# A change to a kernel

A Trainium2 kernel in raw Bass. Each change is traced through the code before it is run; then its result is given, and at the end why.

## The inputs

From the reference program:

~~~python
D_MODEL = 1024
BATCH = 1
SEQ = 256
DEPTH = 2
CHUNK = 64
PLE_DIM = 256
N_A = DEPTH // 2
N_B = DEPTH - N_A
POOL_WINDOWS = (2, 4, 8, 16)
N_POOL_GROUPS = len(POOL_WINDOWS)
POOL_GROUP_DIM = D_MODEL // N_POOL_GROUPS
POOL_WMAX = max(POOL_WINDOWS)
SB_HEADS = 16
SB_HEAD_DIM = D_MODEL // SB_HEADS
SB_SCALE = SB_HEAD_DIM ** -0.5
Q_BLOCK = 128
EPS = 1e-6
MLA_HEADS = 8
MLA_NOPE = 64
MLA_ROPE = 32
MLA_V = 64
MLA_QK = MLA_NOPE + MLA_ROPE
MLA_Q_RANK = 256
MLA_KV_RANK = 128
ROPE_THETA = 10000.0
MOBA_HEADS = 8
MOBA_HEAD_DIM = 64
MOBA_W = MOBA_HEADS * MOBA_HEAD_DIM
MOBA_BLOCK = 256
MOBA_TOPK = 3
MOBA_Q_CHUNK = 16
S5_GROUP = 16
S5_GROUPS = D_MODEL // S5_GROUP
S5_STATE = 64
S5_CHUNK = 128
DT_MIN = 1e-3
DT_MAX = 1e-1
D_FF = 4 * D_MODEL
N_EVEN = (DEPTH + 1) // 2
N_ODD = DEPTH // 2
IN_SIZES = [MLA_Q_RANK, MLA_KV_RANK, MLA_ROPE, MOBA_W, MOBA_W, MOBA_W]
IN_COLS = sum(IN_SIZES)
IN_SPLITS = [int(v) for v in np.cumsum(IN_SIZES)[:-1]]
def setup_inputs(seed=0):
    out = dict(first_inputs(seed))
    for name, value in second_inputs(seed + 1).items():
        if name != "x":
            out[name + "_2"] = value
    return out
def setup_inputs(seed=0):
    import zlib
    import numpy as np
    out = dict(_drawn_inputs(seed))
    spreads = {}
    factors = {'a_norm': 2.715,
     'a_scale': 3.822,
     'kv_norm': 5.144,
     'k_norm': 8.0,
     'b_norm': 5.034,
     'b_q_norm': 8.0,
     'mix_norm_g_2': 6.69,
     'g_cq_2': 8.0,
     'g_ckv_2': 8.0,
     'g_qn_mla_2': 8.0,
     'g_kn_mla_2': 8.0,
     'g_qn_moba_2': 8.0,
     'g_kn_moba_2': 8.0,
     'lam_re_2': 64.0,
     'lam_im_2': 34.816,
     'log_dt_2': 39.88,
     'b_re_2': 46.808,
     'b_im_2': 50.288,
     'c_re_2': 48.664,
     'c_im_2': 51.8,
     'ffn_norm_g_2': 8.0}
    for name, (base, spread) in spreads.items():
        noise = np.random.default_rng([zlib.crc32(name.encode()), seed]).standard_normal(out[name].shape)
        drawn = base * np.exp(spread * noise) if base else spread * noise
        out[name] = __import__('jax').numpy.asarray(drawn.astype(out[name].dtype))
    for name, factor in factors.items():
        out[name] = (out[name] * factor).astype(out[name].dtype)
    return out
~~~

## The kernel

This version passes the check below. Parts that the changes do not touch are left out, as marked.

~~~python
from contextlib import ExitStack
import concourse.bass as bass
from concourse import mybir
F32 = mybir.dt.float32
BF16 = mybir.dt.bfloat16
F32R = mybir.dt.float32r
ALU = mybir.AluOpType
ACT = mybir.ActivationFunctionType
AX_X = mybir.AxisListType.X
P = 128
S, D = 256, 1024
NT = S // P
KC = D // P
# ... lines 14 to 18 left out
NH = 16
HD = 64
MH, MQK, MNOPE, MROPE = 8, 96, 64, 32
G, GI, GP = 64, 16, 64
GH, GQ = 2, 32
L = 8
NC = S // L
# ... lines 26 to 28 left out
QS = (0, 2, 1, 3)
OUT_PIECES = ((0, 0, 512), (0, 512, 1024), (1, 0, 512), (1, 512, 1024))
IN_MLP, TURNS_IN_MLP = FC - 2, FC - 3
FS = tuple(2 * QS[m % 4] + m // 4 for m in range(FC))
UG_BLOCKS = (0, 2, 1, 3)
# ... lines 34 to 40 stand in the diff
WARM, HOLD = 9, 5
KEEP = (0, 3, 12, 5)
SPLIT = ("u", "za", "a_out", "gate0", "k", "v", "q", "zb", "b_out", "gate1", "wc", "wq", "wk", "wv", "w_o",
         "val", "gate", "f1", "f2")
VEC_ROWS = {"a_norm": 8, "a_scale": 8, "kv_norm": 8, "b_norm": 8, "mix0": 8, "ffn0": 8, "mix1": 8, "ffn1": 8,
# ... lines 46 to 72 left out
    half = MROPE // 2
# ... lines 74 to 85 left out
class Units:
    def __init__(self):
        self.at, self.bank, self.before, self.by, self.count = {}, [], [], [], []
        self.last, self.turn, self.banks, self.high = {}, 0, list(range(8)), {}
    def add(self, name, freed_by, bank=None):
        if freed_by == "av":
            self.high[name] = len(self.high) + 1
            freed_by = "v"
        if bank is None:
            bank = self.banks[self.turn % len(self.banks)]
            self.turn += 1
        q = len(self.bank)
        assert name not in self.at, name
        self.at[name] = q
        self.bank.append(bank)
        self.before.append(self.last.get(bank))
        self.by.append(freed_by)
        self.count.append(self.by.count(freed_by))
        self.last[bank] = q
    def done(self, name):
        return self.at[name] + 1
    def emptied(self, name):
        return self.count[self.at[name]]
# ... lines 109 to 112 left out
def gemm(u, stage, blocks, freed_by):
    for nb in range(blocks):
        for t in range(NT):
            u.add((stage, nb, t), freed_by)
def turned(u, stage, n=4):
    for k in range(n):
        u.add(("T", stage, k), "va"[k % 2])
def turned_in_two(u, stage, units=range(4)):
    for k in units:
        u.add(("T", stage, k), "av")
def rolled(u, stage, following, freed_by):
    for nb in range(2):
        if nb:
            turned_in_two(u, following, (0, 1))
        for t in range(NT):
            u.add((stage, nb, t), freed_by)
    if following[0] != "ffn":
        turned_in_two(u, following, (2, 3))
def plan():
# ... lines 132 to 140 left out
    gemm(u, "mixed", 2, "v")
    for nb in range(2):
        for t in range(NT):
            u.add(("ple0", nb, t), "a")
        if nb == 0:
            turned_in_two(u, "mixed")
# ... lines 147 to 181 stand in the diff
    u.add(("T", "c", 1), "v")
    gemm(u, "wq", 1, "a")
    gemm(u, "uq", 2, "a")
    gemm(u, "ukv", 2, "a")
    gemm(u, "wk", 1, "a")
# ... lines 187 to 190 left out
    u.banks, u.turn = [4, 5, 6, 7], 0
# ... lines 192 to 205 left out
    u.banks, u.turn = list(range(8)), 0
# ... lines 207 to 244 left out
    u.banks, u.turn = [4, 5, 6, 7], 2
# ... lines 246 to 267 left out
    u.banks, u.turn = list(range(8)), 4
def loads(w):
# ... lines 270 to 272 left out
    a_in, a_out, w_kv, b_in, b_out = w["a_w_in"][0], w["a_w_out"][0], w["w_kv"], w["b_w_in"][0], w["b_w_out"][0]
    def add(name, parts, reader):
        out.append((name, parts, reader))
    def two(name, a, base, unit):
        for nb in range(2):
# ... lines 278 to 285 left out
    for nb in range(2):
# ... lines 287 to 301 left out
    for half in range(2):
# ... lines 303 to 316 left out
def program(nc, w, out):
# ... lines 318 to 321 left out
    done = u.done
# ... lines 323 to 328 left out
        for half in range(2 if name in order or name[0] == "readout" else 1):
# ... lines 330 to 336 left out
    with ExitStack() as ctx:
        def sb(name, shape, dt=F32):
            return ctx.enter_context(nc.sbuf_tensor(name, shape, dt))
        def sem(name):
            return ctx.enter_context(nc.semaphore(name))
        bank_all = ctx.enter_context(nc.psum_tensor("bank", [P, 8 * 512], F32))
# ... lines 343 to 357 stand in the diff
        whi = sb("whi", [P, PARTS, BLK // 2], F32R)
        wlo = sb("wlo", [P, PARTS, BLK // 2], F32R)
        spare = nc.alloc_sbuf_tensor_at("spare", [P, 2, PARTS, BLK // 2], F32, offset=split_at)
        sig = sb("sig", [P, 2, 512])
        pT = sb("pT", [P, 2, 2, S])
        tneg_r = nc.alloc_sbuf_tensor_at("tneg_r", [P, P], F32R, offset=nc.sbuf_base)
# ... lines 364 to 367 left out
        allneg = sb("allneg", [P, P])
# ... lines 369 to 413 left out
        ple_landed, lam_landed = sem("ple_landed"), sem("lam_landed")
        high_made, low_made, high_turned, inv_ready, gelu_high, relu_ready, first_used, exps_ready = (
# ... lines 416 to 418 left out
        sp_high, sp_low = sem("sp_high"), sem("sp_low")
        diag_ready, z_ready, abs_ready, oz_high, oz_ready = (
            sem(n) for n in ("diag_ready", "z_ready", "abs_ready", "oz_high", "oz_ready"))
# ... lines 422 to 434 left out
        def weights(name, k, n, at=0):
            return ring[:, slot[name], at:at + k * n].rearrange("p (k n) -> p k n", k=k)
        def tok(at, n=D):
            return work[:, at:at + NT * n].rearrange("p (t n) -> p t n", t=NT)
        def bank(name):
            return ps[u.bank[u.at[name]]]
        def bank_pair(stage, c):
            at = 512 * u.bank[u.at[stage, 2 * c]]
            return bank_all[:, at:at + 1024].rearrange("p (b n) -> p b n", b=2)[:, :, 0:384]
        ident, tneg = const("ident"), const("tneg")
        q_tok, k_tok, v_tok, z_tok = (tok(2048 * n) for n in range(4))
        u_tok = q_tok
        zT = work[:, 6144:8192].rearrange("p (c s) -> p c s", c=KC)
        oz = h[:, :, :].rearrange("p t n -> p (t n)").rearrange("p (c s) -> p c s", c=KC)
        diag, neg_rows = sig[:, 0, 0:S].rearrange("p (t n) -> p t n", t=NT), sig[:, 1, 0:S]
        p_tok = work[:, 8192:9216].rearrange("p (l t n) -> p l t n", l=2, t=NT)
        pl_tok = (aux[:, 0:2048].rearrange("p (t n) -> p t n", t=NT), q_tok)
        pools = aux[:, 2048:2048 + NPOOL].rearrange("p (g n) -> p g n", g=4)
# ... lines 453 to 459 stand in the diff
        pooledT = work[:, 2048:4096].rearrange("p (c s) -> p c s", c=KC)
        cT = aux[:, 3200:3968].rearrange("p (c s) -> p c s", c=3)
        turned_qk = {"moba": (sig[:, :, :].rearrange("p b (c s) -> p (b c) s", s=S),
                              pT[:, :, :, :].rearrange("p l c s -> p (l c) s")), "mla": (qT, kT)}
        ropes = aux[:, 2048:3072].rearrange("p (n t h c) -> p n t h c", n=4, t=NT, h=MH)
        probs = aux[:, 3200:4352].rearrange("p (b n) -> p b n", b=3)
# ... lines 466 to 498 left out
        def _(sp):
            def toep_in(part, pairs=(0, 1)):
# ... lines 501 to 507 left out
                for pair in pairs:
                    for s in range(4):
                        rows = bass.AP(tensor=w["scratch_taps"].tensor, ap=[[1024, GI], [64, L], [1, 512]],
                                       offset=((2 * part + pair) * P + 32 * s) * 1024 + 64)
                        if part or pair:
                            sp.wait_ge(toep_landed[s], 16 * (2 * part + pair))
                        sp.dma_start(spare[:, pair, toep_slot[part], 512 * s:512 * s + 512], rows)\
                            .then_inc(toep_landed[s], 16)
            first = blocks[0][1][0][1]
            sp.dma_start(x[:, :, 0:512], w["x"].rearrange("b (t p) n -> p (b t) n", p=P)[:, :, 0:512])\
                .then_inc(x_half_landed[0], 16)
            for kk in range(4):
                sp.dma_start(ring[:, 0, 512 * kk:512 * kk + 512], first[:, kk]).then_inc(piece_landed[kk], 16)
# ... lines 521 to 528 left out
            def ple_in(l):
                sp.dma_start(ple_rows[:, :, :], w["ple_w"][l].rearrange("(k p) n -> p k n", p=P)).then_inc(ple_landed, 16)
            for n, (name, parts, _) in enumerate(blocks):
# ... lines 532 to 535 left out
                if name == ("k", 0):
                    sp.wait_ge(pe_done, done(("ple0", 1, 1)))
                    ple_in(1)
                if name == ("readout", 1):
# ... lines 540 to 542 left out
                    for t in range(NT):
                        for nb in range(2):
                            sp.wait_ge(dve_emptied, u.emptied(("acc", 0, 2 * t + nb)))
# ... lines 546 to 550 left out
                if name in order:
                    (_, src), = parts
                    k, width = src.shape[1] // 2, src.shape[2]
                    for half in range(2):
                        if n >= RING:
# ... lines 556 to 559 left out
                            else:
                                sp.wait_ge(pe_done, done(reader))
# ... lines 562 to 564 left out
                        if n == 2 and half == 0:
                            sp.dma_start(cst[:, P:], w["tables"][:, P:]).then_inc(tables_landed, 16)
                            sp.dma_start(aux[:, 2048:2048 + NPOOL], w["pools"]).then_inc(pools_landed, 16)
# ... lines 568 to 571 left out
                if n >= RING:
# ... lines 573 to 575 left out
                    else:
                        sp.wait_ge(pe_done, done(reader))
                if name[0] == "readout":
                    for b in range(2):
                        sp.wait_ge(readout_stored[b], 32 * (name[1] + 1))
                    for q, (at, src) in enumerate(parts):
# ... lines 582 to 586 left out
                        if name[1] and q == 1:
                            sp.wait_ge(pe_done, done(("inject", 3)))
# ... lines 589 to 594 left out
                for at, src in parts:
                    rows, cols = src.shape[0], src.shape[1] * (src.shape[2] if len(src.shape) > 2 else 1)
# ... lines 597 to 601 left out
            for k, (t, c0, c1) in enumerate(OUT_PIECES):
                sp.wait_ge(dve_emptied, u.emptied(("acc", 1, k)))
# ... lines 604 to 606 left out
        def _(pe):
            def begin(name):
                before = u.before[u.at[name]]
                if before is not None and u.by[before] == "a":
                    pe.wait_ge(act_emptied, u.count[before])
                elif before is not None:
                    pe.wait_ge(dve_emptied, u.count[before])
                return bank(name)
            def emptied(name):
                if u.by[u.at[name]] == "a":
                    pe.wait_ge(act_emptied, u.emptied(name))
                else:
                    pe.wait_ge(dve_emptied, u.emptied(name))
            def weights_here(name, first=False):
                pe.wait_ge(block_landed[slot[name]][0], landed[name, 0] - (16 if first else 0))
                if name[0] == "readout":
                    pe.wait_ge(block_landed[slot[name]][1], landed[name, 1] - (16 if first else 0))
            def turn(stage, src, units=range(4), width=P, chunks=8, ready=None):
                for k in units:
                    b = begin(("T", stage, k))
                    if ready:
                        ready(k)
                    for cc in range(2):
                        c = 2 * k + cc
                        if c < chunks:
                            for t in range(NT):
                                last = pe.transpose(b[0:width, cc * S + t * P:cc * S + t * P + P],
                                                    src[:, t, c * width:(c + 1) * width], ident)
                    last.then_inc(pe_done, 1)
            def three(bank_cols, parts, at, w_high, w_low, first, last):
                high, low = parts
                pe.matmul(bank_cols, high[:, at[0], at[1]], w_high, start=first, stop=False)
                pe.matmul(bank_cols, high[:, at[0], at[1]], w_low, start=False, stop=False)
                return pe.matmul(bank_cols, low[:, at[0], at[1]], w_high, start=False, stop=last)
            def part_views(g, k, width):
                _, _, at = half_of(g)
# ... lines 643 to 655 stand in the diff
                                pe.wait_ge(low_made if kk == 3 else piece_low, half + 1 if kk == 3 else 3 * half + kk + 1)
                            if turned_by == "o1" and nb == 0 and t == 0 and k % 2 == 0:
                                pe.wait_ge(oz_ready, k // 2 + 1)
                            elif turned_by and nb == 0 and t == 0 and k % 2 == 0:
                                emptied(("T", turned_by, k // 2))
                            if gelus and t == 0 and k % 2 == 0:
                                pe.wait_ge(gelu_ready, k // 2 + 2 if k else 1)
                            if gelus and t == 0 and k == 1:
                                pe.wait_ge(gelu_ready, 2)
                            last = three(banks[t][:, 0:width], (hT_hi, hT_lo), (k, slice(t * P, t * P + P)),
                                         w_high[:, kk, :], w_low[:, kk, :], k == 0, k == KC - 1)
                        if half:
                            last.then_inc(pe_done, 1)
                            if amid and t == 0:
                                amid()
                        elif t:
                            last.then_inc(first_used, 1)
                        elif first:
                            first()
                    if between and half == 0:
                        between()
            def x_has(stage):
                return lambda k: emptied((stage, k // 2, 1))
# ... lines 679 to 693 left out
            for stage in ("u", "za"):
                for nb in range(2):
                    product(stage, nb, (stage, nb), turned_by="a" if stage == "u" else None, pieces=(stage, nb) == ("u", 0),
                            first=(lambda: turn("a", x, units=(2, 3), ready=x_landed)) if (stage, nb) == ("u", 0) else None)
# ... lines 698 to 718 left out
            for nb in range(2):
                for t in range(NT):
                    b = begin(("mixed", nb, t))
                    for g in (2 * nb, 2 * nb + 1):
                        emptied(("pool", g))
                        for k in range(2):
# ... lines 725 to 742 stand in the diff
                        lambda: turn(f"x{l}", x, units=(2, 3), ready=x_has(stage))), between=(
                        lambda: turn(following, x, units=(0, 1), ready=x_gated(4 * l))) if nb else None)
            for nb in range(2):
                for t in range(NT):
                    ple(0, nb, t)
# ... lines 748 to 756 left out
            def turned_product(name, between=None):
                banks = [begin((name, 0, n)) for n in range(2)]
                for half in range(2):
# ... lines 760 to 762 left out
                    for c in range(4):
# ... lines 764 to 766 left out
                        for kk in range(4):
                            k = 4 * half + kk
                            pe.matmul(to, w_high[:, kk, cols], hT_hi[:, k, :], start=k == 0 and at == 0, stop=False,
                                      skip_group_check=True)
                            pe.matmul(to, w_high[:, kk, cols], hT_lo[:, k, :], start=False, stop=False,
                                      skip_group_check=True)
                            last = pe.matmul(to, w_low[:, kk, cols], hT_hi[:, k, :], start=False, stop=k == KC - 1,
                                             skip_group_check=True)
                        if half and c % 2:
                            last.then_inc(pe_done, 1)
                        elif half == 0 and c == 3:
                            last.then_inc(first_used, 1)
                    if between and half == 0:
                        between()
# ... lines 781 to 795 stand in the diff
                rows = [slice(HD * odd, HD * odd + HD) for odd in range(2)]
                emptied(("T", "q", c // 2))
                emptied(("T", "k", c // 2))
                for b, r in zip(pair, rows):
                    pe.matmul(b[:, 0:S], kT[r, c, 0:P], qT[r, c, :], start=True, stop=False, skip_group_check=True)
                for b, r in zip(pair, rows):
                    pe.matmul(b[:, S:S + P], kT[r, c, P:S], qT[r, c, P:S], start=False, stop=False,
                              skip_group_check=True)
                for b in pair:
# ... lines 805 to 826 stand in the diff
                    n = 2 * c + odd
                    sides.append((b[HD * odd:HD * odd + HD, at:at + S], v_tok[:, :, n * HD:(n + 1) * HD], sticks[:, n % 4, :]))
                for o, vh, a in sides:
                    pe.matmul(o, vh[:, 0, :], a[:, 0:S], start=True, stop=False, skip_group_check=True)
                for o, vh, a in sides:
# ... lines 832 to 850 stand in the diff
                                                        ready=lambda k: emptied(("wc", 0, 1))))
            weights_here("lowrank")
            wuq = weights("lowrank", 2, 768)
            for nb in range(2):
                for t in range(NT):
                    b = begin(("uq", nb, t))
# ... lines 857 to 869 left out
            def soft_turns(k):
                turn("qmla", qm, units=(k,), width=MQK, ready=lambda k: pe.wait_ge(heads_normed, 6))
                turn("kmla", km, units=(k,), width=MQK, ready=lambda k: pe.wait_ge(heads_normed, 7))
# ... lines 873 to 876 left out
            def score_masks(i, b):
                pe.matmul(b[:, 0:P], bf[:, 0, :], bf[:, 2, :], start=False, stop=False, skip_group_check=True)
                pe.matmul(b[:, S:S + P], bf[:, 0, :], bf[:, 2, :], start=False, stop=True,
                          skip_group_check=True).then_inc(pe_done, 1)
            def mla_scores(i):
# ... lines 882 to 886 left out
                pe.matmul(b[:, P:P + S], tq[0:MQK, i, P:S], tk[0:MQK, i, :], start=False, stop=False,
                          skip_group_check=True)
                score_masks(i, b)
            def moba_scores(i):
                pair = [begin(("scores", i + odd)) for odd in range(2)]
                rows = [slice(HD * odd, HD * odd + HD) for odd in range(2)]
# ... lines 893 to 920 left out
            for i in range(2 * MH + AHEAD + 1):
# ... lines 922 to 931 left out
                if i in MOBA_TURNS:
                    name, k = MOBA_TURNS[i]
                    turn(name, qb if name == "qmoba" else kb, units=(k,),
                         ready=lambda k: pe.wait_ge(heads_normed, 5 if name == "qmoba" else 8))
# ... lines 936 to 939 left out
            def hidden(layer, i, ready):
                name = ("f1", layer, i)
                banks = [begin((name, 0, n)) for n in range(HID_BANKS[layer])]
                for half in range(2):
# ... lines 944 to 946 left out
                    for c in range(4):
# ... lines 948 to 950 left out
                        for kk in range(4):
# ... lines 952 to 954 left out
                            if HID_BANKS[layer] == 4:
                                pe.matmul(b[:, :], w_high[:, kk, cols], hT[:, :, k, :], start=k == 0, stop=False,
                                          skip_group_check=True)
                            else:
                                pe.matmul(b[:, at:at + S], w_high[:, kk, cols], hT_hi[:, k, :],
                                          start=k == 0 and at == 0, stop=False, skip_group_check=True)
                                pe.matmul(b[:, at:at + S], w_high[:, kk, cols], hT_lo[:, k, :], start=False, stop=False,
                                          skip_group_check=True)
# ... lines 963 to 1140 left out
        def _(act):
# ... lines 1142 to 1146 left out
            def filled(name):
                act.wait_ge(pe_done, done(name))
                return bank(name)
# ... lines 1150 to 1175 left out
            def fill(g):
# ... lines 1177 to 1190 left out
                if name[0] in gained:
                    for kk in range(4):
                        n = slice(512 * kk, 512 * kk + 512)
                        ins = act.activation(whi[at][:, n], ring[:, slot[name], cols][:, n], ACT.Copy,
                                             scale=gain(gained[name[0]], 4 * (g % 2) + kk))
# ... lines 1196 to 1198 left out
            def refill(name, half):
                g = 2 * order[name] + half + PARTS
                if g < 2 * len(split_names):
                    fill(g)
# ... lines 1203 to 1211 left out
            def tokens_out(stage, nb, dst, m=None, func=ACT.Copy, width=512):
                for t in range(NT):
                    copy_out((stage, nb, t), dst[:, t, nb * width:(nb + 1) * width], bank((stage, nb, t))[:, 0:width],
                             1.0 if m is None else rstd[:, m, t:t + 1], func)
# ... lines 1216 to 1218 left out
            act.wait_ge(dve_emptied, u.emptied("vec"))
# ... lines 1220 to 1233 left out
            for nb in range(2):
                refill(("u", nb), 0)
                if nb == 0:
                    act.wait_ge(lam_landed, 16)
                    act.activation(lam[:, 22, :], lam[:, 2, :], ACT.Exp).then_inc(dt_ready, 1)
                    root(0)
                if nb:
                    act.wait_ge(zr_ready, 1)
                    act.activation(lam[:, 5, :], lam[:, 3, :], ACT.Exp).then_inc(exp_ready, 1)
                    act.activation(fade8[:, :], lam[:, 3, :], ACT.Exp, scale=float(L)).then_inc(exp_ready, 1)
# ... lines 1244 to 1269 left out
            def gate(name):
# ... lines 1271 to 1275 left out
                act.activation(sig[:, n % 2, :], b[:, :], ACT.Sigmoid).then_inc(act_emptied, 1)
# ... lines 1277 to 1298 left out
            def silu_of_z(n):
                act.wait_ge(dve_emptied, u.emptied((("zb", n // 2), 0, n % 2)))
                zv = zT[:, 2 * n:2 * n + 2, :]
                act.activation(zv, zv, ACT.Silu).then_inc(z_ready, 1)
# ... lines 1303 to 1305 left out
            refill(("zb", 0), 1)
            refill(("zb", 1), 0)
            turned_out("q", [(qT, "q_norm", True)])
            refill(("zb", 1), 1)
# ... lines 1310 to 1344 stand in the diff
            refill(("b_out", 0), 1)
            turned_high("x1", None, (0, 1))
            refill(("b_out", 1), 0)
            refill(("b_out", 1), 1)
            turned_high("x1", None, (2, 3))
# ... lines 1350 to 1372 left out
            for nb in range(2):
                for t in range(NT):
# ... lines 1375 to 1378 left out
                    act.activation(vm[:, t, 256 * nb:256 * nb + 256].rearrange("p (h n) -> p h n", h=4), v[:, :, MNOPE:P],
                                   ACT.Copy, scale=lowr[:, 2 + t:3 + t]).then_inc(act_emptied, 1)
# ... lines 1381 to 1389 left out
            for i in range(2 * MH):
                b = filled(("scores", i))
                act.wait_ge(max_ready, i + 1)
                if i >= 3:
                    act.wait_ge(pe_done, done(("probsT", i - 3)))
# ... lines 1395 to 1397 left out
                act.activation(probs[:, i % 3, P:384], b[:, P:384], ACT.Exp, bias=nmax[:, n, head, 1:2],
                               accum_out=den[:, n, head, 1:2]).then_inc(act_emptied, 1)
                if i in (1, 2):
                    turned_out("qmla", [(turned_qk["mla"][0], "qn_mla", True)], units=(1 + i,), width=MQK)
                if i in MOBA_TURNS:
                    name, k = MOBA_TURNS[i]
                    turned_out(name, [(turned_qk["moba"][name == "kmoba"], "qn_moba" if name == "qmoba" else "kn_moba", True)],
                               units=(k,))
# ... lines 1406 to 1411 left out
            def hidden_high(layer, n):
# ... lines 1413 to 1415 left out
                for k in range(2):
                    if HID_BANKS[layer] == 4:
                        act.wait_ge(hid_made, 2 * (FB * layer + n) + k + 1)
                    else:
                        act.wait_ge(dve_emptied, u.emptied((("f1", layer, n), 0, k)))
# ... lines 1421 to 1520 left out
        def _(dve):
# ... lines 1522 to 1526 left out
            def filled(name):
                dve.wait_ge(pe_done, done(name))
                return bank(name)
            def emptied(name):
                dve.wait_ge(act_emptied, u.emptied(name))
# ... lines 1532 to 1566 left out
            def refill(name, half):
                g = 2 * order[name] + half + PARTS
                if g < 2 * len(split_names):
                    fill(g)
# ... lines 1571 to 1578 left out
            def refills(*names):
                for name in names:
                    refill(name, 0)
                    refill(name, 1)
# ... lines 1583 to 1741 left out
            def s5_taps(f):
                for half in range(GH):
                    b = filled(("taps", f, half))
                    pair = f // 2
# ... lines 1746 to 1758 left out
            dve.tensor_copy(vcols[:, :], b[:, 0:NVEC]).then_inc(dve_emptied, 1)
            dve.wait_ge(dve_emptied, 1)
# ... lines 1761 to 1770 left out
            for name, scale in (("q_norm", HD ** -0.5), ("qn_moba", HD ** -0.5), ("qn_mla", MQK ** -0.5)):
                dve.tensor_scalar(gain(name), gain(name), scale, None, ALU.mult).then_inc(gains_ready, 1)
# ... lines 1773 to 1785 left out
            dve.tensor_copy(tneg_r[:, :], tneg).then_inc(masks_ready, 1)
            for nb in range(2):
                for t in range(NT):
                    b = filled(("mixed", nb, t))
                    emptied(("za", nb, t))
                    dve.tensor_tensor(h[:, t, nb * 512:(nb + 1) * 512], b[:, :], z_tok[:, t, nb * 512:(nb + 1) * 512],
                                      ALU.mult).then_inc(dve_emptied, 1)
# ... lines 1793 to 1799 left out
            def gate_in(name, t, nb, other, free):
# ... lines 1801 to 1805 left out
                if free:
                    ins.then_inc(dve_emptied, 1)
                    dve.wait_ge(dve_emptied, u.emptied(free))
# ... lines 1809 to 1841 left out
            def half_scale(tokens, nb):
                qh, _, n = half_heads(tokens, nb)
                dve.wait_ge(headr_ready, headnorms[0])
                dve.tensor_tensor(qh, qh, rsh[:, n].rearrange("p (t h) -> p t h", t=NT).unsqueeze(3)
                                  .broadcast_to([P, NT, NH // 2, HD]), ALU.mult).then_inc(heads_normed, 1)
# ... lines 1847 to 1852 left out
            emptied(("k", 1, 1))
            half_means(k_tok, 1)
            refill(("q", 0), 0)
            half_scale(k_tok, 1)
            dve.wait_ge(rstd_ready, 2)
# ... lines 1858 to 1865 stand in the diff
            half_scale(q_tok, 0)
# ... lines 1867 to 1872 stand in the diff
            def z_out(n):
                if n == 0:
                    dve.wait_ge(dve_emptied, u.emptied("rows"))
                b = filled((("zb", n // 2), 0, n % 2))
                dve.scalar_tensor_tensor(out=zT[:, 2 * n:2 * n + 2, :], in0=b[:, :].rearrange("p (c s) -> p c s", c=2),
                                         scalar=-1.0, in1=neg_rows.unsqueeze(1).broadcast_to([P, 2, S]),
                                         op0=ALU.mult, op1=ALU.mult).then_inc(dve_emptied, 1)
            z_out(0)
            z_out(1)
            refill(("zb", 0), 1)
            refill(("zb", 1), 0)
            turned_out("q", [(qT, "q_norm", True)])
# ... lines 1885 to 1922 stand in the diff
            for t in range(NT):
                add_to_x("b_out", 0, 0, t)
            refill(("b_out", 0), 1)
            turned_low("x1", None, (0, 1))
            add_to_x("b_out", 1, 1, 0)
# ... lines 1928 to 2013 left out
            def soft_out(m):
# ... lines 2015 to 2019 left out
                dve.tensor_tensor(h[:, :, 256 * m:256 * m + 256].rearrange("p t (n d) -> p n t d", d=HD),
                                  b[:, :].rearrange("p (n t d) -> p n t d", n=4, t=NT),
                                  rd.unsqueeze(3).broadcast_to([P, 4, NT, HD]), ALU.mult).then_inc(dve_emptied, 1)
# ... lines 2023 to 2271 left out
~~~

## The check

Each version is built for the chip and then run in the instruction-level simulator with its race detector on. The run must end, and the outputs must be finite and agree with the reference within bounds. A version can fail by a data race, a semaphore race, a deadlock, NaN or inf, wrong values, a read of memory that it has not written, or a refusal by the build. The simulator fills memory that was never written with NaN and refuses most reads of bytes that still belong to an earlier tile.

## Change 1, to the kernel above

~~~diff
--- before.py
+++ after.py
@@ -34,7 +34,8 @@
 AHEAD = 3
 MOBA_TURNS = {4: ("qmoba", 0), 5: ("qmoba", 1), 6: ("kmoba", 0), 7: ("kmoba", 1)}
 BIG = -1.0e30
-LAG = 2
+PAIR_BANKS = (0, 4, 2)
+PLE_STEPS = {2: 7, 4: 6, 6: 7}
 HID_BANKS = (2, 2)
 LATE_TURN = 1
 REACH = 144
@@ -147,35 +148,47 @@
     rolled(u, "a_out", "x0", "v")
     rolled(u, "gate0", "kv", "a")
     gemm(u, "k", 2, "a")
-    for t in range(NT):
-        u.add(("q", 0, t), "a")
+    gemm(u, "q", 2, "a")
     u.add("rows", "v")
-    for t in range(NT):
-        u.add(("q", 1, t), "a")
     turned(u, "k")
-    gemm(u, ("zb", 0), 1, "v")
+    for n in range(2):
+        u.add((("zb", 0), 0, n), "v", bank=6 + n)
     for k in range(4):
         u.add(("T", "q", k), "va"[k % 2], bank=2 + k)
     for n in range(2):
-        u.add((("zb", 1), 0, n), "v", bank=6 + n)
+        u.add((("zb", 1), 0, n), "v", bank=n)
+    def logits(c):
+        for odd in range(2):
+            u.add(("logits", 2 * c + odd), "", bank=PAIR_BANKS[c % 3] + odd)
+    def sums(c):
+        for odd in range(2):
+            u.add(("loga", 2 * c + odd), "a", bank=PAIR_BANKS[c % 3] + odd)
+    def values(c):
+        if c % 2:
+            u.add(("stick_out", c // 2), "v", bank=6 + c // 2 % 2)
+    logits(0)
+    for t in range(NT):
+        u.add(("v", 0, t), "a", bank=6 + t)
+    logits(1)
+    logits(2)
+    sums(0)
+    for t in range(NT):
+        u.add(("v", 1, t), "a", bank=6 + t)
+    for i in range(1, NH // 2):
+        if i + 2 < NH // 2:
+            logits(i + 2)
+        sums(i)
+        if i in PLE_STEPS:
+            u.add(("ple1", (i - 1) // 4, (i - 1) // 2 % 2), "v", bank=PLE_STEPS[i])
+        values(i - 1)
+    values(NH // 2 - 1)
+    u.add(("ple1", 1, 1), "a", bank=6)
     for nb in range(2):
+        if nb:
+            turned_in_two(u, "x1", (0, 1))
         for t in range(NT):
-            u.add(("v", nb, t), "a", bank=2 + 4 * nb + t)
-    for j in range(NH // 2 + LAG + 1):
-        for i in (2 * j, 2 * j + 1):
-            if i < NH:
-                u.add(("logits", i), "", bank=i % 6)
-        if j == LAG:
-            for n in range(3):
-                u.add(("ple1", n // NT, n % NT), "v", bank=6 + n % 2)
-        for i in (2 * (j - LAG), 2 * (j - LAG) + 1):
-            if 0 <= i < NH:
-                u.add(("loga", i), "a", bank=i % 6)
-        for i in (2 * (j - LAG - 1), 2 * (j - LAG) - 1):
-            if i >= 0 and i % 4 == 3:
-                u.add(("stick_out", i // 4), "v", bank=6 + i // 4 % 2)
-    u.add(("ple1", 1, 1), "a", bank=5)
-    rolled(u, "b_out", "x1", "v")
+            u.add(("b_out", nb, t), "v", **({} if nb else {"bank": 2 + t}))
+    turned_in_two(u, "x1", (2, 3))
     rolled(u, "gate1", "mix0", "a")
     gemm(u, "wc", 1, "a")
     u.add(("T", "c", 0), "v")
@@ -343,15 +356,15 @@
         ps = [bank_all[:, 512 * i:512 * i + 512] for i in range(8)]
         x = sb("x", [P, NT, D])
         h = sb("h", [P, NT, D])
-        sp_hi = nc.alloc_sbuf_tensor_at("sp_hi", [P, 4, 384], F32R, offset=nc.sbuf_base)
-        sp_lo = nc.alloc_sbuf_tensor_at("sp_lo", [P, 4, 384], F32R, offset=nc.sbuf_base + 4 * KC * S)
         hT = sb("hT", [P, 2, KC, S], F32R)
         hT_hi, hT_lo = hT[:, 0], hT[:, 1]
         ple_rows = nc.alloc_sbuf_tensor_at("ple_rows", [P, 2, D], F32, offset=nc.sbuf_base)
         xg_at = nc.alloc_sbuf_tensor_at("xg_at", [P, 8 * S], F32, offset=nc.sbuf_base)
         hidT_hi = sb("hidT_hi", [P, 4, S], F32R)
         hidT_lo = sb("hidT_lo", [P, 4, S], F32R)
+        sp_hi = nc.alloc_sbuf_tensor_at("sp_hi", [P, 4, 384], F32R, offset=nc.sbuf_base + 4 * 2048)
         work = sb("work", [P, 12288])
+        sp_lo = nc.alloc_sbuf_tensor_at("sp_lo", [P, 4, 384], F32R, offset=nc.sbuf_base + 4 * 1536)
         aux = sb("aux", [P, 5504])
         ring = sb("ring", [P, RING, BLK])
         split_at = nc.sbuf_base
@@ -453,7 +466,7 @@
         qT = work[:, 8192:10240].rearrange("p (c s) -> p c s", c=KC)
         kT = work[:, 10240:12288].rearrange("p (c s) -> p c s", c=KC)
         squares = aux[:, 0:2048]
-        logs, sps, sticks = (aux[:, 1536 * n:1536 * n + 1536].rearrange("p (b n) -> p b n", b=4) for n in range(3))
+        logs, sticks = (aux[:, 1536 * n:1536 * n + 1536].rearrange("p (b n) -> p b n", b=4) for n in (0, 2))
         qm, km = tok(0, MH * MQK), tok(1536, MH * MQK)
         vm, qb, kb, vb = (tok(3072 + 1024 * n, 512) for n in range(4))
         cbuf = tok(7168, 416)
@@ -643,13 +656,15 @@
                 return (v[at].rearrange("p (k n) -> p k n", n=width) for v in (whi, wlo))
             def product(stage, nb, name, width=512, turned_by=None, gelus=False, between=None, first=None, pieces=False,
                         amid=None):
-                banks = [begin((stage, nb, t)) for t in range(NT)]
+                banks = {}
                 for half in range(2):
                     g = 2 * order[name] + half
                     w_high, w_low = part_views(g, 4, width)
                     if not pieces:
                         pe.wait_ge(low_made, g + 1)
                     for t in range(NT):
+                        if half == 0:
+                            banks[t] = begin((stage, nb, t))
                         for kk in range(4):
                             k = 4 * half + kk
                             if pieces and t == 0:
@@ -725,18 +740,21 @@
                             last = pe.matmul(b[:, (g % 2) * S:(g % 2) * S + S], pooledT[:, 2 * g + k, t * P:(t + 1) * P],
                                              wg[:, g, k, :], start=(k == 0), stop=(k == 1))
                     last.then_inc(pe_done, 1)
-            def ple(l, nb, t):
-                b = begin((f"ple{l}", nb, t))
-                pe.wait_ge(ple_landed, 16 * (l + 1))
-                emptied(("pT", l))
-                for k in range(2):
+            def ple(l, nb, t, ks=(0, 1)):
+                b = bank((f"ple{l}", nb, t))
+                if 0 in ks:
+                    begin((f"ple{l}", nb, t))
+                    pe.wait_ge(ple_landed, 16 * (l + 1))
+                    emptied(("pT", l))
+                for k in ks:
                     last = pe.matmul(b[:, :], pT[:, l, k, t * P:(t + 1) * P],
                                      ple_rows[:, k, nb * 512:(nb + 1) * 512], start=(k == 0), stop=(k == 1))
-                last.then_inc(pe_done, 1)
-            def out_and_gate(l, stage, turned):
+                if 1 in ks:
+                    last.then_inc(pe_done, 1)
+            def out_and_gate(l, stage, turned, first=None, amid=None):
                 for nb in range(2):
-                    product(stage, nb, (stage, nb), turned_by=turned, between=(
-                        lambda: turn(f"x{l}", x, units=(0, 1), ready=x_has(stage))) if nb else None)
+                    product(stage, nb, (stage, nb), turned_by=turned, first=None if nb else first, between=(
+                        lambda: turn(f"x{l}", x, units=(0, 1), ready=x_has(stage))) if nb else amid)
                 following = ("kv", "mix0")[l]
                 for nb in range(2):
                     product(f"gate{l}", nb, (f"gate{l}", nb), turned_by=f"x{l}", first=None if nb else (
@@ -781,15 +799,13 @@
             for nb in range(2):
                 product("k", nb, ("k", nb), turned_by="kv", first=None if nb else (
                     lambda: turn("kv", x, units=(2, 3), ready=x_gated(0))))
-            product("q", 0, ("q", 0))
+            for nb in range(2):
+                product("q", nb, ("q", nb))
             rows_of_rstd()
-            product("q", 1, ("q", 1))
             turn("k", k_tok, ready=lambda k: pe.wait_ge(heads_normed, 1 + k // 2))
             turned_product(("zb", 0))
             turned_product(("zb", 1),
                            between=lambda: turn("q", q_tok, ready=lambda k: pe.wait_ge(heads_normed, 3 + k // 2)))
-            for nb in range(2):
-                product("v", nb, ("v", nb))
             pe.wait_ge(masks_ready, 5)
             def stick_logits(c):
                 pair = [begin(("logits", 2 * c + odd)) for odd in range(2)]
@@ -805,22 +821,28 @@
                     pe.matmul(b[:, 0:P], bf[:, 0, :], bf[:, 1, :], start=False, stop=False, skip_group_check=True)
                     pe.matmul(b[:, S:S + P], bf[:, 0, :], bf[:, 1, :], start=False, stop=False,
                               skip_group_check=True).then_inc(pe_done, 1)
-            def stick_logs(n):
-                b = bank(("loga", n))
-                pe.wait_ge(sp_ready, n // 2 + 1)
-                pe.matmul(b[:, P:S], allneg[:, :], sps[:, n % 4, S:S + P], start=False, stop=False,
-                          skip_group_check=True)
-                pe.wait_ge(sp_high, n // 2 + 1)
-                pe.matmul(b[:, 0:384], tneg_r[:, :], sp_hi[:, n % 4, :], start=False, stop=False, skip_group_check=True)
-                pe.wait_ge(sp_low, n // 2 + 1)
-                pe.matmul(b[:, 0:384], tneg_r[:, :], sp_lo[:, n % 4, :], start=False, stop=True,
-                          skip_group_check=True).then_inc(pe_done, 1)
+            def stick_sums(c):
+                pair = [bank(("loga", 2 * c + odd)) for odd in range(2)]
+                at = 2 * (c % 2)
+                pe.wait_ge(sp_ready, c + 1)
+                for odd, b in enumerate(pair):
+                    pe.matmul(b[:, P:S], allneg[:, :], logs[:, at + odd, S:S + P], start=False, stop=False,
+                              skip_group_check=True)
+                pe.wait_ge(sp_high, c + 1)
+                for odd, b in enumerate(pair):
+                    pe.matmul(b[:, 0:384], tneg_r[:, :], sp_hi[:, at + odd, :], start=False, stop=False,
+                              skip_group_check=True)
+            def stick_sums_low(c):
+                pe.wait_ge(sp_low, c + 1)
+                for odd in range(2):
+                    b = bank(("loga", 2 * c + odd))
+                    pe.matmul(b[:, 0:384], tneg_r[:, :], sp_lo[:, 2 * (c % 2) + odd, :], start=False, stop=True,
+                              skip_group_check=True).then_inc(pe_done, 1)
             def stick_values(c):
                 name = ("stick_out", c // 2)
                 b = begin(name) if c % 2 == 0 else bank(name)
                 at = S * (c % 2)
-                if c < 2:
-                    emptied(("v", 1, 1))
+                emptied(("v", c // 4, 1))
                 emptied(("loga", 2 * c + 1))
                 sides = []
                 for odd in range(2):
@@ -832,19 +854,26 @@
                     last = pe.matmul(o[:, P:S], vh[:, 1, :], a[:, S:384], start=False, stop=True, skip_group_check=True)
                 if c % 2:
                     last.then_inc(pe_done, 1)
-            for j in range(NH // 2 + LAG + 1):
-                if j < NH // 2:
-                    stick_logits(j)
-                if j == LAG:
-                    for n in range(3):
-                        ple(1, n // NT, n % NT)
-                for i in (2 * (j - LAG), 2 * (j - LAG) + 1):
-                    if 0 <= i < NH:
-                        stick_logs(i)
-                if j > LAG:
-                    stick_values(j - LAG - 1)
-            ple(1, 1, 1)
-            out_and_gate(1, "b_out", "o1")
+            def sums_behind_logits(i):
+                stick_sums(i)
+                if i + 2 < NH // 2:
+                    stick_logits(i + 2)
+                stick_sums_low(i)
+            product("v", 0, ("v", 0), between=lambda: stick_logits(0))
+            stick_logits(1)
+            product("v", 1, ("v", 1), between=lambda: sums_behind_logits(0))
+            for i in range(1, NH // 2 - 1):
+                sums_behind_logits(i)
+                ple(1, (i - 1) // 4, (i - 1) // 2 % 2, ks=((i - 1) % 2,))
+                stick_values(i - 1)
+            def last_sums():
+                stick_sums(NH // 2 - 1)
+                stick_sums_low(NH // 2 - 1)
+                stick_values(NH // 2 - 2)
+            def last_values():
+                stick_values(NH // 2 - 1)
+                ple(1, 1, 1)
+            out_and_gate(1, "b_out", "o1", first=last_sums, amid=last_values)
             product("wc", 0, "wc", width=416, turned_by="mix0",
                     first=lambda: turn("mix0", x, units=(2, 3), ready=x_gated(4)))
             product("wq", 0, "wq", between=lambda: turn("c", cbuf, units=range(2), chunks=3,
@@ -1310,35 +1339,46 @@
             silu_of_z(2)
             silu_of_z(3)
             act.preload_act_table_set("natural_log_exp_and_others")
-            for nb in range(2):
-                refill(("v", nb), 0)
-                tokens_out("v", nb, v_tok, 1)
-                if nb == 0:
-                    refill(("v", 0), 1)
+            def pair_of(j):
+                return slice(2 * (j % 2), 2 * (j % 2) + 2)
+            def stick_abs(j):
+                filled(("logits", 2 * j + 1))
+                if j >= 2:
+                    act.wait_ge(sp_low, j - 1)
+                act.activation(logs[:, pair_of(j), :], bank_pair("logits", j), ACT.Abs).then_inc(abs_ready, 1)
+            def stick_logarithms(j):
+                a = logs[:, pair_of(j), :]
+                act.wait_ge(abs_ready, j + 1)
+                act.activation(a, a, ACT.Exp, scale=-1.0).then_inc(exps_ready, 1)
+                act.wait_ge(exps_ready, j + 1)
+                act.activation(a, a, ACT.Ln, bias=1.0).then_inc(logs_ready, 1)
+            def stick_exp(c):
+                filled(("loga", 2 * c + 1))
+                act.activation(sticks[:, pair_of(c), :], bank_pair("loga", c), ACT.Exp).then_inc(act_emptied, 2)
             def oz_split(m):
                 act.wait_ge(dve_emptied, u.emptied(("stick_out", m)))
                 act.activation(hT_hi[:, 2 * m:2 * m + 2, :], oz[:, 2 * m:2 * m + 2, :], ACT.Copy).then_inc(oz_high, 1)
-            for j in range(NH // 2 + LAG):
-                two = slice(2 * (j % 2), 2 * (j % 2) + 2)
-                if j < NH // 2:
-                    filled(("logits", 2 * j + 1))
-                    if j >= 2:
-                        act.wait_ge(sp_ready, j - 1)
-                    act.activation(logs[:, two, :], bank_pair("logits", j), ACT.Abs).then_inc(abs_ready, 1)
-                    act.wait_ge(abs_ready, j + 1)
-                    act.activation(logs[:, two, :], logs[:, two, :], ACT.Exp, scale=-1.0).then_inc(exps_ready, 1)
-                if j >= LAG:
-                    c = j - LAG
-                    filled(("loga", 2 * c + 1))
-                    act.activation(sticks[:, 2 * (c % 2):2 * (c % 2) + 2, :], bank_pair("loga", c), ACT.Exp)\
-                        .then_inc(act_emptied, 2)
-                if j < NH // 2:
-                    act.wait_ge(exps_ready, j + 1)
-                    act.activation(logs[:, two, :], logs[:, two, :], ACT.Ln, bias=1.0).then_inc(logs_ready, 1)
-                else:
-                    oz_split(j - NH // 2)
+            refill(("v", 0), 0)
+            stick_abs(0)
+            stick_logarithms(0)
+            tokens_out("v", 0, v_tok, 1)
+            refill(("v", 0), 1)
+            stick_abs(1)
+            stick_logarithms(1)
+            refill(("v", 1), 0)
+            stick_exp(0)
+            stick_abs(2)
+            stick_logarithms(2)
+            tokens_out("v", 1, v_tok, 1)
+            for i in range(1, NH // 2):
+                if i + 2 < NH // 2:
+                    stick_abs(i + 2)
+                stick_exp(i)
+                if i + 2 < NH // 2:
+                    stick_logarithms(i + 2)
+                if i in (3, 5, 7):
+                    oz_split((i - 3) // 2)
             copy_out(("ple1", 1, 1), pl_tok[1][:, 1, 512:D])
-            oz_split(2)
             oz_split(3)
             refill(("v", 1), 1)
             refill(("b_out", 0), 0)
@@ -1858,8 +1898,6 @@
             for t in range(NT):
                 dve.tensor_scalar(diag[:, t, :], ident, rstd[:, 1, t:t + 1], None, ALU.mult).then_inc(diag_ready, 1)
             refill(("q", 0), 1)
-            b = filled("rows")
-            dve.tensor_copy(neg_rows, b[:, 0:S]).then_inc(dve_emptied, 1)
             emptied(("q", 0, 1))
             half_means(q_tok, 0)
             refill(("q", 1), 0)
@@ -1867,6 +1905,8 @@
             refill(("q", 1), 1)
             emptied(("q", 1, 1))
             half_means(q_tok, 1)
+            b = filled("rows")
+            dve.tensor_copy(neg_rows, b[:, 0:S]).then_inc(dve_emptied, 1)
             turned_out("k", [(kT, "k_norm", True)])
             refill(("zb", 0), 0)
             half_scale(q_tok, 1)
@@ -1885,38 +1925,51 @@
             z_out(2)
             z_out(3)
             refill(("zb", 1), 1)
-            refills(("v", 0))
-            refill(("v", 1), 0)
+            refill(("v", 0), 0)
+            def softplus(j):
+                two = slice(2 * (j % 2), 2 * (j % 2) + 2)
+                dve.wait_ge(logs_ready, j + 1)
+                dve.scalar_tensor_tensor(out=logs[:, two, :], in0=bank_pair("logits", j), scalar=0.0,
+                                         in1=logs[:, two, :], op0=ALU.max, op1=ALU.add).then_inc(sp_ready, 1)
+                if j >= 2:
+                    dve.wait_ge(pe_done, done(("loga", 2 * j - 3)))
+                dve.wait_ge(sp_ready, j + 1)
+                dve.tensor_copy(sp_hi[:, two, :], logs[:, two, :]).then_inc(sp_high, 1)
+                dve.wait_ge(sp_high, j + 1)
+                dve.tensor_tensor(sp_lo[:, two, :], logs[:, two, :], sp_hi[:, two, :],
+                                  ALU.subtract).then_inc(sp_low, 1)
+            def ple_out(nb, t):
+                b = filled(("ple1", nb, t))
+                dve.tensor_copy(pl_tok[1][:, t, 512 * nb:512 * nb + 512], b[:, :]).then_inc(dve_emptied, 1)
+            def gated(m):
+                b = filled(("stick_out", m))
+                dve.wait_ge(z_ready, m + 1)
+                dve.tensor_tensor(oz[:, 2 * m:2 * m + 2, :], b[:, :].rearrange("p (c s) -> p c s", c=2),
+                                  zT[:, 2 * m:2 * m + 2, :], ALU.mult).then_inc(dve_emptied, 1)
             def oz_low(m):
                 c = slice(2 * m, 2 * m + 2)
                 dve.wait_ge(oz_high, m + 1)
                 dve.tensor_tensor(hT_lo[:, c, :], oz[:, c, :], hT_hi[:, c, :], ALU.subtract).then_inc(oz_ready, 1)
-            for j in range(NH // 2 + LAG + 1):
-                for n in ((0,), (1, 2), ())[min(j, 2)]:
-                    nb, t = divmod(n, NT)
-                    b = filled(("ple1", nb, t))
-                    dve.tensor_copy(pl_tok[1][:, t, 512 * nb:512 * nb + 512], b[:, :]).then_inc(dve_emptied, 1)
-                if j < NH // 2:
-                    two = slice(2 * (j % 2), 2 * (j % 2) + 2)
-                    dve.wait_ge(logs_ready, j + 1)
-                    if j >= 2:
-                        dve.wait_ge(pe_done, done(("loga", 2 * j - 3)))
-                    dve.scalar_tensor_tensor(out=sps[:, two, :], in0=bank_pair("logits", j), scalar=0.0,
-                                             in1=logs[:, two, :], op0=ALU.max, op1=ALU.add).then_inc(sp_ready, 1)
-                    dve.wait_ge(sp_ready, j + 1)
-                    dve.tensor_copy(sp_hi[:, two, :], sps[:, two, :]).then_inc(sp_high, 1)
-                    dve.wait_ge(sp_high, j + 1)
-                    dve.tensor_tensor(sp_lo[:, two, :], sps[:, two, :], sp_hi[:, two, :],
-                                      ALU.subtract).then_inc(sp_low, 1)
-                if j > LAG + 1 and (j - LAG) % 2 == 0:
-                    k = (j - LAG - 2) // 2
-                    b = filled(("stick_out", k))
-                    dve.wait_ge(z_ready, k + 1)
-                    dve.tensor_tensor(oz[:, 2 * k:2 * k + 2, :], b[:, :].rearrange("p (c s) -> p c s", c=2),
-                                      zT[:, 2 * k:2 * k + 2, :], ALU.mult).then_inc(dve_emptied, 1)
-                if j >= NH // 2 and j < NH // 2 + LAG:
-                    oz_low(j - NH // 2)
+            softplus(0)
+            refill(("v", 0), 1)
+            softplus(1)
+            refill(("v", 1), 0)
+            softplus(2)
+            softplus(3)
+            ple_out(0, 0)
+            gated(0)
+            softplus(4)
+            softplus(5)
+            ple_out(0, 1)
+            gated(1)
+            oz_low(0)
+            softplus(6)
+            softplus(7)
+            oz_low(1)
+            ple_out(1, 0)
+            gated(2)
             oz_low(2)
+            gated(3)
             oz_low(3)
             refill(("v", 1), 1)
             refill(("b_out", 0), 0)
~~~

### Trace

1. The diff, hunk by hunk.
   - Constants: `LAG` goes; `PAIR_BANKS`, `PLE_STEPS` arrive.
   - Plan: `q` contiguous before `rows`; zb0 in banks 6,7; zb1 in 0,1; v in 6,7; logits and loga in pairs (0,1),(4,5),(2,3); `stick_out` and `ple1` in 6,7; b_out nb 0 in 2,3.
   - Buffers: `sp_hi` moves from hT into `work`, `sp_lo` into `aux`; `sps` goes and softplus is written in place in `logs`.
   - `product` calls `begin` lazily; `ple` splits by k; `out_and_gate` gains hooks.
   - PE stick loop, ACT loop and DVE loop are re-ordered; the DVE copy of `rows` moves down.

2. Addresses. `sp_hi` is placed just before `work` is allocated, 8192 bytes up: work[2048:3584], inside `k_tok` (2048 to 4096). `v_tok` 4096:6144, `zT` 6144:8192, `qT` and `kT` from 8192 and `q_tok` 0:2048 stay clear. `sp_lo` is aux[1536:3072], between `logs` (0:1536) and `sticks` (3072:4608). `k_tok` was last read by `turn("k", ...)`; DVE has since waited for zb1, later on the same PE stream. `squares` (aux 0:2048) was DVE's own work, and PE waits for DVE's later q turns before the logits. Does the v product still need hT? It does, and nothing now overwrites it: `oz_split(0)` follows `tokens_out("v", 1, ...)` on ACT.

3. `pe_done` counts need PE order to equal plan order. PE: q0, q1, rows, T k, zb0, T q (between halves), zb1. Then v0 half 0, logits 0, v0 half 1, logits 1, v1 half 0, logits 2, loga 0, v1 half 1. The plan adds logits(0), v0, logits(1), logits(2), sums(0), v1: equal, since v increments only in half 1. Trip i=2: stick_sums(2) has no increment, logits 4, loga 2, ple(0,0) at k=1, stick_out 0; the plan says the same. i=4 gives ple (0,1), stick_out 1; i=6 gives (1,0), stick_out 2. The tail: b_out half 0 increments `first_used`, loga 7 in `first`, stick_out 3 and ple (1,1) between halves, then b_out. Equal again.

4. Release counts. "a": v0 two, loga 0 two, v1 two, loga 1 to 7, ple (1,1). ACT runs tokens_out v0, stick_exp(0), tokens_out v1, stick_exp(1..7), copy_out. "v": ple00, out0, ple01, out1, ple10, out2, out3; DVE runs exactly that. Earlier, `rows` is still released before T k 0,2, then zb0, T q 0,2, zb1. All match.

5. Bank reuse. logits(3) goes to 0,1 after loga 0, and `begin` waits for stick_exp(0). logits(7) goes to 4,5 after loga 4. b_out 0 takes 2,3 after loga 5; loga 6 and 7 lie in 0,1 and 4,5. Bank 7: v1 t1, ple00, out1, ple10, out3. Bank 6: v1 t0, out0, ple01, out2, ple11. ple00 is open from i=1 to i=2 in bank 7 while values(0),(1) use bank 6. ple01 is open in bank 6 at i=3,4 while out1 is in 7. ple10 in 7 with out2 in 6. So no `start=True` clears a neighbour's open group; the zero region in the Trainium skill's PSUM page is one bank × the quadrants written, and no open `ple1` group shares a bank with an open `stick_out` group.

6. In-place `logs`: PE now reads `logs[:, at + odd, S:S + P]`, yet `stick_abs(j)` waits only `sp_low` j-1 and the logits of j. Can abs(2) overwrite slot 0 while PE reads it? `sums_behind_logits(0)` issues stick_sums(0) before stick_logits(2), and the wait is on logits 5, the last of pair 2. By the Trainium skill's TensorE page matmuls complete in program order, so the read is over. For j=7: stick_sums(5) precedes logits 7. DVE's reads by the subtract are covered by `sp_low >= j - 1`.

7. `sp_hi` and `sp_lo` slots: softplus(j) rewrites slot j%2 after `done(("loga", 2*j - 3))`, the second loga of pair j-2, which follows every high and low matmul. The softplus write itself precedes that wait, but it only touches `logs`, ordered in step 6. ACT's Abs, Exp and Ln on one slot are chained by `abs_ready`, `exps_ready`, `logs_ready`; `stick_sums` waits `sp_ready` before accumulating in a bank that DVE read.

8. `sticks`: stick_exp(c) overwrites slot c%2, last read by values(c-2). That is issued at iteration c-1, before loga c, and stick_exp waits on loga 2c+1. For c=7, values(5) is at i=6. Values for c<4 read heads 0 to 7, columns 0:512, which v nb 0 wrote; `c // 4` selects the right wait.

9. Deadlock around v. PE v1 t0 needs ACT's tokens_out v0, which needs logits 0 (between halves) and v0, both issued. stick_sums(0) needs softplus(0), which needs logs 0; DVE's preceding refill(v0,0) needs only v0's first half. ACT's refill(v1,0) needs v1's first half, which precedes the sums. ACT then reaches stick_exp(0) and tokens_out v1; values(0) and ple00 open behind them.

10. Deadlock at the tail. b_out half 0 waits `oz_ready` 2 before stick_sums(7) is issued. oz_low(1) follows softplus(7) on DVE, whose logits 7 went out at i=5 and whose logs come from ACT at i=5; oz_split(1) needs stick_out 1, from i=4. None needs loga 7. Its weights come from refills ending at (v,1),0; `PARTS` is left out, but the same refills precede the sticks in both versions. Half 1 waits for oz_ready 3 and 4, fed by out2 (i=6) and by out3, issued between halves. gated(2) and oz_low(2) need nothing later.
    stick_out 3 begins in bank 7 once ple_out(1,0) has run, after oz_low(1): available.

11. `rows` now follows both q products; DVE reads it after `emptied(("q", 1, 1))`, and T k needs only `heads_normed` 1 and 2, already made. `neg_rows` is written before z_out(0). zb0 in 6,7 and zb1 in 0,1 wait for their plan predecessors.

12. Lazy `begin`: moved later only within its own product; each bank's first matmul still follows its wait. b_out 1 and T x1 take round-robin banks, shifted for gate1 and later. `before` is computed from the plan, so the waits follow. Some later units are left out, and no printed line shows a cycle.

13. Legality: softplus has one PSUM input and one SBUF input; F32 `allneg` times F32 `logs` repeats the types of `sps`; `sp_hi` and `sp_lo` keep F32R. `bank_pair` needs adjacent banks, and (0,1),(4,5),(2,3) are.

14. Weighing: the riskiest access is ACT's Abs over `logs` that PE reads, closed by stick_sums(i) being issued before stick_logits(i+2). Counts, banks and tail order agree, so the forecast is a pass, with some doubt for the shifted banks in omitted parts.

Verdict before the run: it passes the check (chance of passing: 85 in 100).

### Result

The version passed the check. It also gave the right result on a Trainium2 chip.

## Why change 1 passed

A near version failed with a data race:

~~~text
PsumBankConflict: PSUM bank conflict (core 0): Activation READ(bank) and the earlier PE WRITE(bank) both use PSUM bank 0, partitions 0-31, and nothing orders them: the earlier instruction is PE instruction #1030 and engine Activation is only synchronized with PE instructions through #1029.
Prior Instruction I-1615 :  PE Matmult wait:S[sp_low]>=1 out=[dt.float32@bank_set:[[4096, 128], [1, 384]]] in=[dt.float32r@sp_lo_52_set:[[1536, 128], [1, 384]], dt.float32r@tneg_r_54_set:[[128, 128], [1, 128]]] start_tensor_calc=False stop_tensor_calc=True tile_size=(128, 128) tile_position=(0, 0)  update:S[pe_done]++1
[cut]
~~~

From that version to this one:

~~~diff
--- before.py
+++ after.py
@@ -171,6 +171,6 @@
         u.add(("v", 0, t), "a", bank=6 + t)
     logits(1)
+    logits(2)
     sums(0)
-    logits(2)
     for t in range(NT):
         u.add(("v", 1, t), "a", bank=6 + t)
~~~

`pe_done` is one counter, and `done(name)` is the name's position in the plan plus one. The rule, from the code, is that the plan must list units in the order in which PE increments. The risky place is `sums_behind_logits(0)`: `stick_sums(0)` increments nothing, `stick_logits(2)` increments twice, and only then does `stick_sums_low(0)` increment for units 0 and 1 of `loga`. The passing plan matches with `logits(2)` before `sums(0)`.

The near version had `sums(0)` first. With N the count after `logits(1)`, its plan gave `("loga", 1)` the value N+2. PE reached N+2 at the second `logits(2)` increment, so the wait in `stick_exp(0)`, `filled(("loga", 2 * c + 1))`, could end before the `sp_lo` matmuls wrote banks 0 and 1.

The message fits. PE instruction #1030 waits `S[sp_low]>=1`, reads `sp_lo` and writes bank 0; Activation is ordered only through #1029, likely the last matmul of `logits(2)`. The reader is not named beyond Activation's read of bank 0, so `stick_exp(0)` is likely. The Trainium skill's PSUM page says such an overlap on one bank and quadrant raises an error on the chip; the near version on a chip is not run.

The trace in hindsight. Step 3 decided it: its order "logits 2, loga 0, v1 half 1" is the order that the near version's plan broke. Step 5's bank table and step 6's read of `logs` also recount correctly.

Step 10 is false where it says "the same refills precede the sticks in both versions". DVE now runs `refill(("v", 0), 1)` after `softplus(0)` and `refill(("v", 1), 0)` after `softplus(1)`; ACT likewise interleaves them with its stick steps. The order is still free of a cycle.

Step 10's weight supply and step 12's later banks rested on left-out lines; the passing run settles both for the simulator, and the correct chip result supports them there. Step 2's account of `squares` also rested on left-out lines.

To carry over. When a change re-orders PE work counted by one semaphore whose wait values come from a separate plan, list the increments in issue order, including those nested between two halves of a group, and compare them with the plan entry by entry.
